# A change to a kernel

A Trainium2 kernel in Tile for eight cores. Each change is traced through the code before it is run; then its result is given, and at the end why.

## The inputs

From the reference program:

~~~python
D_MODEL = 2048
BATCH = 1
SEQ = 256
DEPTH = 1
SB_HEADS = 8
SB_HEAD_DIM = 128
SB_WIDTH = SB_HEADS * SB_HEAD_DIM
Q_BLOCK = 128
S5_WIDTH = 1024
S5_GROUP = 16
S5_GROUPS = S5_WIDTH // S5_GROUP
S5_STATE = 64
ML_HEADS = 4
ML_HEAD_DIM = 256
ML_WIDTH = ML_HEADS * ML_HEAD_DIM
ML_CHUNK = 64
ML_CONV = 4
N_GROUPS = 4
EXPERTS_PER_GROUP = 8
N_EXPERTS = N_GROUPS * EXPERTS_PER_GROUP
TOP_K = 2
EXPERT_FF = 256
EPS = 1e-6
IN_SIZES = (SB_WIDTH, SB_WIDTH, SB_WIDTH,
            S5_WIDTH,
            ML_WIDTH, ML_WIDTH, ML_WIDTH, ML_WIDTH,
            ML_HEADS, ML_HEADS,
            D_MODEL, D_MODEL, D_MODEL)
IN_COLS = sum(IN_SIZES)
kernel_name = "hybrid_sb_s5_mlstm_hmoe_adaln"
~~~

The reference program's inputs, by name, type and shape, before any split over the cores:

~~~text
x: bfloat16 [1, 256, 2048]
c: bfloat16 [1, 2048]
norm_mix_g: bfloat16 [1, 2048]
norm_moe_g: bfloat16 [1, 2048]
final_g: bfloat16 [2048]
w_ada: bfloat16 [1, 2048, 12288]
b_ada: bfloat16 [1, 12288]
w_in: bfloat16 [1, 2048, 14344]
ml_conv: bfloat16 [1, 4, 2048]
ml_i_bias: bfloat16 [1, 4]
ml_f_bias: bfloat16 [1, 4]
s5_lam_re: bfloat16 [1, 64, 64]
s5_lam_im: bfloat16 [1, 64, 64]
s5_log_dt: bfloat16 [1, 64]
s5_b_re: bfloat16 [1, 64, 64, 16]
s5_b_im: bfloat16 [1, 64, 64, 16]
s5_c_re: bfloat16 [1, 64, 16, 64]
s5_c_im: bfloat16 [1, 64, 16, 64]
s5_d: bfloat16 [1, 1024]
s5_w_glu: bfloat16 [1, 1024, 1024]
p_sb: bfloat16 [1, 1024, 2048]
p_s5: bfloat16 [1, 1024, 2048]
p_ml: bfloat16 [1, 1024, 2048]
w_out: bfloat16 [1, 2048, 2048]
moe_w_group: bfloat16 [1, 2048, 4]
moe_b_group: bfloat16 [1, 4]
moe_w_router: bfloat16 [1, 2048, 32]
moe_b_router: bfloat16 [1, 32]
moe_w1: bfloat16 [1, 32, 2048, 256]
moe_w3: bfloat16 [1, 32, 2048, 256]
moe_w2: bfloat16 [1, 32, 256, 2048]
~~~

## The kernel

This version passes the check below. Parts that the changes do not touch are left out, as marked.

~~~python
import numpy as np
import ml_dtypes
from concourse import mybir
import concourse.bass as bass
from concourse.replica_groups import get_cc_xor_peer_info
BF = mybir.dt.bfloat16
F32 = mybir.dt.float32
F16 = mybir.dt.float16
ACT = mybir.ActivationFunctionType
OP = mybir.AluOpType
AX = mybir.AxisListType
MAGIC = 12582912.0
TWO_PI = 6.283185307179586
D = 2048
EPS = 1e-6
CAP = 32
DBG = None
C8 = ("core_a", "core_b", "hbm")
GROUPS = [list(range(8))]
O_Q, O_K, O_V, O_U = 0, 1024, 2048, 3072
O_MQ, O_MK, O_MV, O_MO = 4096, 5120, 6144, 7168
O_IF, O_G = 8192, 8200
def input_shard_spec():
    return {
        "s5_lam_re": (None, C8, None),
        "s5_lam_im": (None, C8, None),
        "s5_log_dt": (None, C8),
        "s5_b_re": (None, C8, None, None),
        "s5_b_im": (None, C8, None, None),
        "s5_c_re": (None, C8, None, None),
        "s5_c_im": (None, C8, None, None),
        "s5_d": (None, C8),
        "s5_w_glu": (None, None, C8),
        "p_sb": (None, None, C8),
        "p_s5": (None, None, C8),
        "p_ml": (None, None, C8),
        "w_out": (None, None, C8),
        "norm_moe_g": (None, C8),
        "final_g": (C8,),
        "moe_w_group": (None, C8, None),
        "moe_w_router": (None, C8, None),
        "moe_w1": (None, C8, None, None),
        "moe_w3": (None, C8, None, None),
        "moe_w2": (None, C8, None, None),
    }
def kernel(tc, ins, outs):
    nc = tc.nc
    out = outs[0]
    V, S, P, T = nc.vector, nc.scalar, nc.gpsimd, nc.tensor
    SYNC = mybir.DependencyInfo(mybir.DependencyClass.Sync, mybir.DependencyReason.DATA)
    pid = nc.partition_id()
    head = pid // 2
    par = pid % 2
    opp = 1 - par
    sel_np = np.zeros((4, 8, 2, 128), np.float32)
    for h in range(4):
        sel_np[h, h, 0, :] = 1.0
        sel_np[h, 4 + h, 1, :] = 1.0
    sel_dram = nc.inline_tensor(sel_np.reshape(32, 256), name="selhead")
    p_ = np.arange(128)
    cb = np.zeros((128, 168), np.float32)
    cb[:, 0:128] = np.eye(128)
    cb[:, 128:136] = (p_[:, None] // 16) == np.arange(8)[None, :]
    for i in range(4):
        cb[:, 136 + i * 8:144 + i * 8] = (2 * i + p_[:, None] // 64) == np.arange(8)[None, :]
    cb_dram = nc.inline_tensor(cb.astype(ml_dtypes.bfloat16), name="cblob")
    bulk = []
    gates = []
    INFLIGHT = 1100000
    def wload(dst, src, eng=None):
        d = (eng or nc.sync).dma_start(out=dst, in_=src)
        size = 2
        for n_ in dst.shape:
            size *= n_
        out_ = size
        for old, bytes_ in reversed(bulk):
            out_ += bytes_
            if out_ > INFLIGHT:
                tc.add_manual_dep(d.ins, old.ins.name, SYNC, reason="throttle")
                break
        for g in gates:
            tc.add_manual_dep(d.ins, g.ins.name, SYNC, reason="gate")
        gates.clear()
        bulk.append((d, size))
        return d
    def wsplit(t, src, n, parts=4):
        for h_ in range(parts):
            a, b = h_ * n // parts, (h_ + 1) * n // parts
            wload(t[:, a:b], src[:, a:b])
    import contextlib
    es = contextlib.ExitStack()
    with es:
        es.enter_context(tc.manual_schedule())
        cpool = es.enter_context(tc.sbuf_pool(name="const", bufs=1))
        wpool = es.enter_context(tc.sbuf_pool(name="w", bufs=9))
        psum = es.enter_context(tc.psum_pool(name="ps", bufs=8))
        es_early = contextlib.ExitStack()
        epool = es_early.enter_context(tc.sbuf_pool(name="early", bufs=1))
        def ps(shape=(128, 512), dt=F32, name="ps"):
            return psum.tile(list(shape), dt, name=name, tag="ps")
        def wunit(name):
            return wpool.tile([128, 16, 256], BF, name=name, tag="w8")
        ones_bf = cpool.tile([128, 256], BF, name="ones_bf")
        P.memset(ones_bf[:], 1.0)
        blob = cpool.tile([128, 168], BF, name="blob")
        id_bf, mC, mB = blob[:, 0:128], blob[:, 128:136], blob[:, 136:168].rearrange("p (a b) -> p a b", a=4)
        cmask = cpool.tile([128, 384], BF, name="cmask")
        ustr = cpool.tile([128, 128], BF, name="ustr")
        negm = cpool.tile([128, 384], BF, name="negm")
        P.memset(negm[:], 0.0)
        ltri = cpool.tile([128, 128], F32, name="ltri")
        def tri(dst, src, sign, base, fill, n):
            P.affine_select(out=dst, in_=src, pattern=[[sign, n]], compare_op=OP.is_ge, fill=fill, base=base, channel_multiplier=-sign)
        neg_half = cpool.tile([128, 4], F32, name="neg_half")
        P.memset(neg_half[:], -0.5)
        vB = cpool.tile([64, 128], BF, name="vB")
        P.memset(vB[:], 0.0)
        ones_f = cpool.tile([128, 256], F32, name="ones_f")
        P.memset(ones_f[:], 1.0)
        id_f = cpool.tile([128, 128], F32, name="id_f")
        P.affine_select(out=id_f[:], in_=ones_f[:, 0:128], pattern=[[-1, 128]], compare_op=OP.is_equal, fill=0.0, base=0, channel_multiplier=1)
        iot = epool.tile([128, 256], F32, name="iot")
        P.iota(iot[:], pattern=[[1, 256]], base=0, channel_multiplier=0, allow_small_or_imprecise_dtypes=True)
        xq = epool.tile([128, 2, 260], F16, name="xq")
        P.memset(xq[:, :, 0:4], 0.0)
        cst = cpool.tile([16, 128], BF, name="cst")
# ... lines 127 to 129 left out
        vA = cpool.tile([24, 128], BF, name="vA")
        nc.scalar.dma_start(out=vA[0:16, :], in_=ins["norm_mix_g"][0, :].rearrange("(k q) -> k q", q=128))
        nc.scalar.dma_start(out=vA[16:24, :], in_=bada[0:4, bass.ds(pid * 2, 2), :])
        xs_ = epool.tile([128, 2, D], BF, name="x", tag="A8")
        for tt in range(2):
            wload(xs_[:, tt, :], ins["x"][0, tt * 128:(tt + 1) * 128, :])
        wada = ins["w_ada"][0].rearrange("(k p) (s c) -> s p k c", p=128, c=D)
        a1 = [wunit("ash"), wunit("asc")]
        for s in range(2):
            wsplit(a1[s], wada[s][:, :, bass.ds(pid * 256, 256)], 16)
        e1i = cpool.tile([128, 12], F32, name="e1i")
# ... lines 141 to 144 left out
        ldt = cpool.tile([4, 2], BF, name="ldt")
        nc.gpsimd.dma_start(out=ldt[:], in_=ins["s5_log_dt"][0, :].rearrange("(i g) -> i g", g=2))
        nc.gpsimd.dma_start(out=vB[32:40, :], in_=ins["ml_conv"][0].rearrange("j (b q) -> j b q", q=128)[:, bass.ds(par * 8 + head * 2, 2), :])
        bnat = [cpool.tile([128, 4, 16], BF, name="bre"), cpool.tile([128, 4, 16], BF, name="bim")]
        cnat = [cpool.tile([128, 64], BF, name="cre"), cpool.tile([128, 64], BF, name="cim")]
# ... lines 150 to 153 left out
        ss1 = cpool.tile([128, 2], F32, name="ss1")
        xnT = cpool.tile([128, 16, 256], F16, name="xnT", tag="X8")
        S.activation(xnT[:, 0:8, :].rearrange("p a b -> p (a b)"), xs_[:, 0, :], ACT.Square, accum_out=ss1[:, 0:1])
        V.scalar_tensor_tensor(xnT[:, 8:16, :].rearrange("p a b -> p (a b)"), xs_[:, 1, :], 1.0, xs_[:, 1, :], OP.mult, OP.mult, accum_out=ss1[:, 1:2])
        id_h = cpool.tile([128, 128], F16, name="id_h")
        V.tensor_copy(id_h[:], id_bf)
        cps = ps((128, 1024), BF, "cps")
        T.transpose(cps[:, 0:16], cst[:], id_bf[0:16, 0:16])
        cact = cpool.tile([128, 16], F16, name="cact")
        S.activation(cact[:], cps[:, 0:16], ACT.Silu)
        xsl = cpool.tile([128, 2, 256], BF, name="xsl")
        S.copy(xsl[:], xs_[:, :, bass.ds(pid * 256, 256)])
        T.transpose(cps[:, 64:88], vA[:], id_bf[0:24, 0:24])
        vecA = cpool.tile([128, 24], F32, name="vecA")
        V.tensor_copy(vecA[:], cps[:, 64:88])
        e1o = cpool.tile([128, 8, 12], F32, name="e1o")
        e2o = cpool.tile([128, 8, 256], F16, name="e2o", tag="E2O")
        y_2 = cpool.tile([128, 2, 8, 256], F16, name="y_2", tag="YA")
        y_sb, y_s5 = y_2[:, 0], y_2[:, 1]
        y_ml = cpool.tile([128, 8, 256], F16, name="y_ml")
        e4t = cpool.tile([128, 2, 8, 256], F16, name="e4o")
        e4o = [e4t[:, 0], e4t[:, 1]]
        e4s = cpool.tile([128, 8, 2], F32, name="e4s")
        xA = cpool.tile([128, 2, 256], F16, name="xA")
        xB = cpool.tile([128, 2, 256], F16, name="xB")
        xC = cpool.tile([128, 2, 512], F16, name="xC")
        xD = cpool.tile([128, 2, 256], F16, name="xD")
        cc1 = es.enter_context(contextlib.ExitStack())
        cc = cc1.enter_context(tc.collective(replica_groups=GROUPS, shared_outs=[e1o[:], e2o[:], y_2[:], y_ml[:], xA[:], xB[:], xC[:], xD[:], e4t[:], e4s[:]], sems=12))
        sm = list(cc.sems)
        def gather(dst, src, sem, pat="R p f -> S p R f"):
            inc = cc.remote_dma_broadcast_einops(dst, src, remote_sem=sem, repeat=pat)
            cc.wait_inc(sem, inc, acquire=[dst])
        def pair_send(dst, src, sem):
            incs = set()
            for arm in tc.SwitchCoreId([mybir.EngineType.Pool], n=128):
                to = get_cc_xor_peer_info(arm.logical, 1, node_id_4=arm.node_id_4)
                cc.remote_dma(dst[:, arm.logical % 2, :], src, remote_sem=sem, pid=to.peer_pid, routing_id=to.peer_routing_id, dma_engine_mask=to.peer_dma_mask)
                incs.add(bin(to.peer_dma_mask).count("1"))
            (inc,) = incs
            cc.wait_inc(sem, inc, acquire=[dst[:]])
        rs1 = cpool.tile([128, 2], F32, name="rs1")
        xn16 = cpool.tile([128, 2, D], F16, name="xn16", tag="T8")
        V.tensor_scalar(rs1[:], ss1[:], 1.0 / D, EPS, OP.mult, OP.add)
        P.tensor_tensor(rs1[:], rs1[:], neg_half[:, 0:2], OP.pow)
        ifb = cpool.tile([8, 1], BF, name="ifb")
        nc.gpsimd.dma_start(out=ifb[0:4, :], in_=ins["ml_i_bias"][0, :].rearrange("(a b) -> a b", b=1))
        nc.gpsimd.dma_start(out=ifb[4:8, :], in_=ins["ml_f_bias"][0, :].rearrange("(a b) -> a b", b=1))
        sel = cpool.tile([8, 2, 128], F32, name="sel")
        nc.gpsimd.dma_start(out=sel[:].rearrange("a b c -> a (b c)"), in_=sel_dram[bass.ds(head * 8, 8), :])
        for tt in range(2):
            V.tensor_scalar(xn16[:, tt, :], xs_[:, tt, :], rs1[:, tt:tt + 1], None, OP.mult)
        eps1 = ps(name="eps1")
        def matvec(s):
            for j in range(2):
                for k in range(16):
                    T.matmul(eps1[:, s * 2 + j:s * 2 + j + 1], lhsT=a1[s][:, k, j * 128:(j + 1) * 128], rhs=cact[:, k:k + 1], start=(k == 0), stop=(k == 15))
        matvec(0)
        def xtr(kq):
            xp = ps((128, 1024), F16, "xp")
            for k4 in range(4):
                k = kq * 4 + k4
                for tt in range(2):
                    T.transpose(xp[:, k4 * 256 + tt * 128:k4 * 256 + tt * 128 + 128], xn16[:, tt, k * 128:(k + 1) * 128], id_h[:])
            if kq % 2 == 0:
                V.tensor_copy(xnT[:, kq * 4:kq * 4 + 4, :].rearrange("p a b -> p (a b)"), xp[:])
            else:
                S.copy(xnT[:, kq * 4:kq * 4 + 4, :].rearrange("p a b -> p (a b)"), xp[:])
        xtr(0)
        vps = ps((128, 1024), BF, "vps")
        T.transpose(vps[:, 0:64], vB[:], id_bf[0:64, 0:64])
        vecB = cpool.tile([128, 64], F32, name="vecB")
        V.tensor_copy(vecB[:], vps[:, 0:64])
        dtr = cpool.tile([4, 2, 64], F32, name="dtr")
        V.tensor_copy(dtr[:], ldt[:].unsqueeze(2).to_broadcast([4, 2, 64]))
        dps = ps(name="dps")
        T.transpose(dps[:, 0:4], dtr[:].rearrange("a b c -> a (b c)"), id_f[0:4, 0:4])
        dts = cpool.tile([128, 4], F32, name="dts")
        S.activation(dts[:], dps[:, 0:4], ACT.Exp)
        sv = cpool.tile([128, 24, 4], F32, name="sv")
        def c4(i):
            return sv[:, i, :]
        lre, lim = vecB[:, 1:5], vecB[:, 5:9]
        A_, PH, N_, HF, TA, T1, EM1, RR, SH, SB_, EB, NRE, NIM, DEN, RDEN, CR, CI, TMP, TMP2, CB = range(20)
        V.tensor_tensor(c4(A_), lre, dts[:], OP.mult)
        V.tensor_tensor(c4(PH), lim, dts[:], OP.mult)
        V.tensor_scalar(c4(PH), c4(PH), 1.0 / TWO_PI, None, OP.mult)
        V.tensor_scalar(c4(N_), c4(PH), MAGIC, MAGIC, OP.add, OP.subtract)
        V.tensor_tensor(c4(PH), c4(PH), c4(N_), OP.subtract)
        S.activation(c4(TA), c4(A_), ACT.Tanh, scale=0.5)
        S.activation(c4(SH), c4(PH), ACT.Sin, scale=TWO_PI / 2)
        S.activation(c4(SB_), c4(PH), ACT.Sin, scale=TWO_PI)
        xtr(1)
        matvec(1)
        e1_ready = V.tensor_tensor(e1i[:, 0:4], eps1[:, 0:4], vecA[:, 16:20], OP.add)
        gather(e1o[:], e1i[:], sm[0])
        for kq in (2, 3):
            xtr(kq)
        dgc = epool.tile([128, 8, 128], BF, name="dgc", tag="A4")
        for j in range(4):
            for r in range(2):
                P.tensor_scalar(dgc[:, r * 4 + j, :], id_bf, vecB[:, 32 + j * 2 + r:33 + j * 2 + r], None, OP.mult)
        win = ins["w_in"][0].rearrange("(k p) c -> p k c", p=128)
        def wl256(t, off, idx):
            wsplit(t, win[:, :, bass.ds(idx * 256 + off, 256)], 16)
        w_a, w_b, w_c, w_d = wunit("w_a"), wunit("w_b"), wunit("w_c"), wunit("w_d")
        w_g = [wunit(f"w_g{b}") for b in range(3)]
        wl256(w_a, O_U, par * 16 + head)
        wqk = win[:, :, bass.ds((par * 4 + head) * 256 + O_Q, 256)]
        wload(w_b[:, 0:4], wqk[:, 0:4])
        gates.append(e1_ready)
        for h_ in range(1, 4):
            wload(w_b[:, h_ * 4:h_ * 4 + 4], wqk[:, h_ * 4:h_ * 4 + 4])
        wl256(w_c, O_MQ, par * 4 + head)
        wl256(w_d, O_V, par * 16 + head)
        wl256(w_g[0], O_G, pid)
        wglu = epool.tile([128, 8, 128], BF, name="wglu")
        wload(wglu[:], ins["s5_w_glu"][0].rearrange("(r p) c -> p r c", p=128))
        for b in (1, 2):
            wl256(w_g[b], O_G + b * D, pid)
        wpa = cpool.tile([128, 2, 8, 256], BF, name="wpa", tag="WA")
        wpm = cpool.tile([128, 8, 256], BF, name="wpm", tag="WM")
        wp = [wpa[:, 0], wpa[:, 1], wpm[:]]
        for nm, t_ in (("p_sb", wp[0]), ("p_s5", wp[1]), ("p_ml", wp[2])):
            wsplit(t_, ins[nm][0].rearrange("(r p) c -> p r c", p=128), 8, 2)
        a2 = {}
        def wlada(q):
            a2[q] = wunit(f"ada{q}")
            wsplit(a2[q], wada[q][:, :, bass.ds(pid * 256, 256)], 16)
        wlada(3)
        wlada(2)
        wlada(4)
        wlada(5)
        wo = wunit("wo")
        wsplit(wo, ins["w_out"][0].rearrange("(k p) c -> p k c", p=128), 16)
        bg = cpool.tile([128, 3, 256], F32, name="bg")
        rows = cpool.tile([1, 5, 256], BF, name="rows")
        badaw = ins["b_ada"][0, :].rearrange("(o s c) -> o s c", o=1, s=6)
        for i, s in enumerate((2, 4, 5)):
            nc.gpsimd.dma_start(out=rows[:, i, :], in_=badaw[:, s, bass.ds(pid * 256, 256)])
        nc.gpsimd.dma_start(out=rows[:, 3, :], in_=ins["norm_moe_g"][0:1, :])
        nc.gpsimd.dma_start(out=rows[:, 4, :], in_=ins["final_g"][:].rearrange("(o c) -> o c", o=1))
        gng = cpool.tile([128, 2, 256], BF, name="gng")
        brt = cpool.tile([128, 36], BF, name="brt")
        nc.gpsimd.dma_start(out=brt[:, 0:4], in_=ins["moe_b_group"][0, :].partition_broadcast(128))
        nc.gpsimd.dma_start(out=brt[:, 4:36], in_=ins["moe_b_router"][0, :].partition_broadcast(128))
        wrb = cpool.tile([128, 2, 36], BF, name="wrb")
        nc.gpsimd.dma_start(out=wrb[:, :, 0:4], in_=ins["moe_w_group"][0].rearrange("(j p) e -> p j e", p=128))
        nc.gpsimd.dma_start(out=wrb[:, :, 4:36], in_=ins["moe_w_router"][0].rearrange("(j p) e -> p j e", p=128))
        Asc = cpool.tile([128, 16], F32, name="Asc")
        Ash = cpool.tile([128, 16], F32, name="Ash")
        V.scalar_tensor_tensor(Asc[:].rearrange("p (r j) -> p r j", j=2), e1o[:, :, 2:4], 1.0, vecA[:, 0:16].rearrange("p (r j) -> p r j", j=2), OP.add, OP.mult)
        V.tensor_copy(Ash[:].rearrange("p (r j) -> p r j", j=2), e1o[:, :, 0:2])
        hT = epool.tile([128, 16, 256], F16, name="hT", tag="A8")
        for k in range(16):
            if k % 3 == 2:
                S.activation(hT[:, k, :], xnT[:, k, :], ACT.Identity, bias=Ash[:, k:k + 1], scale=Asc[:, k:k + 1])
            else:
                V.tensor_scalar(hT[:, k, :], xnT[:, k, :], Asc[:, k:k + 1], Ash[:, k:k + 1], OP.mult, OP.add)
        def projT(dst, w):
            for k in range(16):
                T.matmul(dst, lhsT=w(k), rhs=hT[:, k, :], start=(k == 0), stop=(k == 15))
        def proj2(w, dst, snd, sem):
            pp2 = ps(name="pp2")
            for r in range(2):
                projT(pp2[:, r * 256:(r + 1) * 256], lambda k: w[:, k, r * 128:(r + 1) * 128])
            pv = pp2[:].rearrange("p (c t) -> p c t", c=2)
            S.copy(snd[:], pv[:, bass.ds(opp, 1), :])
            S.copy(dst[:, bass.ds(par, 1), :], pv[:, bass.ds(par, 1), :])
            pair_send(dst, snd[:, 0, :], sem)
        sA = epool.tile([128, 1, 256], F16, name="sA")
        sB = epool.tile([128, 1, 256], F16, name="sB")
        sC = epool.tile([128, 512], F16, name="sC")
        sD = epool.tile([128, 2, 128], F16, name="sD")
        proj2(w_a, xA, sA, sm[5])
        uT = xA[:, 0, :]
        angrnd = cpool.tile([128, 2, 4, 256], F32, name="angrnd", tag="T8")
        ang, rnd = angrnd[:, 0], angrnd[:, 1]
        cosT = epool.tile([128, 4, 256], F16, name="cosT")
        sinT = epool.tile([128, 4, 256], F16, name="sinT")
        V.tensor_tensor(ang, iot[:].unsqueeze(1).to_broadcast([128, 4, 256]), c4(PH).unsqueeze(2).to_broadcast([128, 4, 256]), OP.mult)
        V.tensor_scalar(rnd, ang, MAGIC, MAGIC, OP.add, OP.subtract)
        V.tensor_tensor(rnd, ang, rnd, OP.subtract)
        S.activation(sinT[:], rnd, ACT.Sin, scale=TWO_PI)
        S.activation(ang, rnd, ACT.Sin, scale=TWO_PI / 2)
        S.activation(ang, ang, ACT.Square, scale=2.0 ** 0.5)
        proj2(w_b, xB, sB, sm[6])
        V.tensor_scalar(c4(T1), c4(TA), -1.0, 1.0, OP.mult, OP.add)
        V.reciprocal(c4(T1), c4(T1))
# ... lines 343 to 360 left out
        bb = cpool.tile([128, 2, 4, 16], F32, name="bb")
        btmp = cpool.tile([128, 4, 16], F32, name="btmp")
        def bc(i):
            return c4(i).unsqueeze(2).to_broadcast([128, 4, 16])
# ... lines 365 to 370 left out
        bexp = epool.tile([128, 2, 4, 8, 16], BF, name="bexp", tag="D2")
        for ri in range(2):
            V.tensor_tensor(bexp[:, ri], bb[:, ri].unsqueeze(2).to_broadcast([128, 4, 8, 16]), mB.unsqueeze(3).to_broadcast([128, 4, 8, 16]), OP.mult)
        cexp = epool.tile([128, 2, 8, 64], BF, name="cexp", tag="E2")
        for ri in range(2):
            V.tensor_tensor(cexp[:, ri], cnat[ri][:].unsqueeze(1).to_broadcast([128, 8, 64]), mC.unsqueeze(2).to_broadcast([128, 8, 64]), OP.mult)
        Bm = epool.tile([128, 2, 4, 128], BF, name="Bm")
# ... lines 378 to 383 left out
        Cm = epool.tile([128, 3, 4, 128], BF, name="Cm")
# ... lines 385 to 393 left out
        bu = [epool.tile([128, 4, 256], F16, name="bur"), epool.tile([128, 4, 256], F16, name="bui")]
        for ri in range(2):
            for h2 in range(2):
                bp = ps(name="bp")
                for q in range(2):
                    T.matmul(bp[:, q * 256:(q + 1) * 256], lhsT=Bm[:, ri, h2 * 2 + q, :], rhs=uT, start=True, stop=True)
                S.copy(bu[ri][:, h2 * 2:h2 * 2 + 2, :].rearrange("p a b -> p (a b)"), bp[:])
        cv = cps2[:].rearrange("p (r i c) -> p r i c", r=2, i=4)
        dgD = cpool.tile([128, 128], BF, name="dgD")
        S.copy(Cm[:, 0], cv[:, 0])
        S.mul(Cm[:, 1], cv[:, 0], -1.0)
        S.mul(Cm[:, 2], cv[:, 1], -1.0)
        S.mul(dgD[:], id_bf, vecB[:, 0:1])
        mp = ps(name="mp")
        for r in range(2):
            projT(mp[:, r * 256:(r + 1) * 256], lambda k: w_c[:, k, r * 128:(r + 1) * 128])
        S.copy(xq[:, :, 4:260], mp[:].rearrange("p (a b) -> p a b", a=2))
        ifs = cpool.tile([8, 256], F32, name="ifs")
        ifb_f = cpool.tile([8, 1], F32, name="ifb_f")
        V.tensor_copy(ifb_f[:], ifb[:])
        V.tensor_scalar(ifs[:], ifp[0:8, 0:256], ifb_f[:], None, OP.add)
        t03 = cpool.tile([128, 4, 4, 256], F16, name="s5t", tag="T8")
# ... lines 416 to 428 left out
        zr = epool.tile([128, 4, 256], F16, name="zr", tag="D2")
        zi = epool.tile([128, 4, 256], F16, name="zi", tag="E2")
        def scan(dst, src, i):
            V.tensor_tensor_scan(dst[:, i, :], c4(RR)[:, i:i + 1].to_broadcast([128, 256]), src[:, i, :], 0.0, OP.mult, OP.add)
        scan(zr, t0, 0)
        scan(zr, t0, 1)
        cbc = cpool.tile([128, 16, 128], F16, name="cbc", tag="Q4")
        P.tensor_copy(cbc[:], cact[:].unsqueeze(2).to_broadcast([128, 16, 128]))
        zps = ps(name="zps")
        T.matmul(zps[:, 0:256], lhsT=xB[:, 1, 0:128], rhs=xB[:, 0, :], start=True, stop=True)
        T.matmul(zps[:, 256:384], lhsT=xB[:, 1, 128:256], rhs=xB[:, 0, 128:256], start=True, stop=True)
        zm = epool.tile([128, 384], F32, name="zm")
        V.scalar_tensor_tensor(zm[:], zps[:, 0:384], 128.0 ** -0.5, negm[:], OP.mult, OP.add)
        sp = epool.tile([128, 384], F32, name="sp")
        V.scalar_tensor_tensor(sp[:], zm[:], -1.0, zm[:], OP.mult, OP.min)
        S.activation(sp[:], sp[:], ACT.Exp)
        ib = ps(name="ib")
        T.matmul(ib[:, 0:256], lhsT=sel[:, 0, :], rhs=ifs[:], start=True, stop=True)
        T.matmul(ib[:, 256:512], lhsT=sel[:, 1, :], rhs=ifs[:], start=True, stop=True)
        cp = ps(name="cp")
        for r in range(2):
            for j in range(4):
                T.matmul(cp[:, r * 256:(r + 1) * 256], lhsT=dgc[:, r * 4 + j, :], rhs=xq[:, r, 1 + j:257 + j], start=(j == 0), stop=(j == 3))
        cth = epool.tile([128, 512], F16, name="cth")
        S.activation(cth[:], cp[:], ACT.Tanh, scale=0.5)
        lf = epool.tile([128, 256], F32, name="lf")
        le = epool.tile([128, 256], F32, name="le")
        fpre = epool.tile([128, 256], F32, name="fpre")
        V.tensor_copy(fpre[:], ib[:, 256:512])
        V.scalar_tensor_tensor(lf[:], fpre[:], -1.0, fpre[:], OP.mult, OP.min)
        S.activation(le[:], lf[:], ACT.Exp)
        scan(zr, t0, 2)
        V.scalar_tensor_tensor(sC[:], cth[:], 1.0, cp[:], OP.add, OP.mult)
        V.tensor_copy(xC[:, bass.ds(par, 1), :], sC[:].unsqueeze(1))
        pair_send(xC, sC[:], sm[7])
        qkT = xC[:].rearrange("p s (r t) -> p (s r) t", r=2)
        scan(zr, t0, 3)
        for i in range(4):
            scan(zi, t2, i)
        S.activation(sp[:], sp[:], ACT.Ln, bias=1.0)
        V.scalar_tensor_tensor(sp[:], zm[:], 0.0, sp[:], OP.max, OP.add)
        S.activation(le[:], le[:], ACT.Ln, bias=1.0)
        V.scalar_tensor_tensor(lf[:], ib[:, 256:512], 0.0, le[:], OP.min, OP.subtract)
        vps3 = ps(name="vps3")
        for tt in range(2):
            for k in range(16):
                T.matmul(vps3[:, tt * 256:(tt + 1) * 256], lhsT=hT[:, k, tt * 128:(tt + 1) * 128], rhs=w_d[:, k, :], start=(k == 0), stop=(k == 15))
        vv = vps3[:].rearrange("p (t c) -> p t c", t=2)
        S.copy(sD[:], vv[:, :, bass.ds(opp * 128, 128)])
        S.copy(xD[:].rearrange("p s (t c) -> p s t c", t=2)[:, bass.ds(par, 1)], vv[:, :, bass.ds(par * 128, 128)].unsqueeze(1))
        pair_send(xD, sD[:].rearrange("p t c -> p (t c)"), sm[8])
        vsb = xD[:, 0, :].rearrange("p (t c) -> p t c", t=2)
        vml = xD[:, 1, :].rearrange("p (t c) -> p t c", t=2)
        pr = [bu[0][:], bu[1][:], t1, t3]
        V.tensor_tensor(pr[0], zr[:], cosT[:], OP.mult)
        V.tensor_tensor(pr[1], zi[:], sinT[:], OP.mult)
        V.tensor_tensor(pr[2], zr[:], sinT[:], OP.mult)
        P.tensor_tensor(pr[3], zi[:], cosT[:], OP.mult)
        gth = cpool.tile([128, 3, 512], F16, name="gth")
        gp_ = {}
        def gate(b, r):
            if r == 0:
                gp_[b] = ps(name="gp")
            projT(gp_[b][:, r * 256:(r + 1) * 256], lambda k: w_g[b][:, k, r * 128:(r + 1) * 128])
            if r == 1:
                S.activation(gth[:, b, :], gp_[b][:], ACT.Tanh, scale=0.5)
        gate(0, 0)
        rps = ps(name="rps")
        T.matmul(rps[:, 0:256], lhsT=ltri[:], rhs=sp[:, 0:256], start=True, stop=False)
        T.matmul(rps[:, 128:256], lhsT=ones_f[:, 0:128], rhs=sp[:, 256:384], start=False, stop=True)
        T.matmul(rps[:, 256:384], lhsT=ltri[:], rhs=sp[:, 256:384], start=True, stop=True)
        yps = ps(name="yps")
        T.matmul(yps[:, 0:256], lhsT=dgD[:], rhs=uT, start=True, stop=False)
        for q in range(4):
            for i in range(4):
                T.matmul(yps[:, 0:256], lhsT=Cm[:, (0, 1, 2, 2)[q], i, :], rhs=pr[q][:, i, :], start=False, stop=(q == 3 and i == 3))
        yg = cpool.tile([128, 256], F16, name="yg")
        S.activation(yg[:], yps[:, 0:256], ACT.Gelu_apprx_tanh)
        gather(e2o[:], yg[:], sm[1])
        th = epool.tile([128, 256], F32, name="th")
        S.activation(th[:], xA[:, 1, :], ACT.Tanh, scale=0.5)
        V.tensor_tensor(zm[:], zm[:], rps[:, 0:384], OP.subtract)
        wsb = epool.tile([128, 384], F16, name="wsb")
        S.activation(wsb[:], zm[:], ACT.Exp)
        gate(0, 1)
        Bc = epool.tile([128, 256], F32, name="Bc")
        V.tensor_tensor_scan(Bc[:], ones_f[:], lf[:], 0.0, OP.mult, OP.add)
        aa = epool.tile([128, 256], F32, name="aa")
        V.tensor_tensor(aa[:], ib[:, 0:256], Bc[:], OP.subtract)
        Mx = epool.tile([128, 256], F32, name="Mx")
        V.tensor_tensor_scan(Mx[:], aa[:], aa[:], 0.0, OP.max, OP.max)
        en = epool.tile([128, 256], F32, name="en")
        V.tensor_tensor(en[:], Bc[:], Mx[:], OP.add)
        S.activation(en[:], en[:], ACT.Exp, scale=-1.0)
        ap_ = cpool.tile([128, 2], F32, name="ap_")
        jnk = epool.tile([128, 128], F32, name="jnk")
        for b in range(2):
            V.scalar_tensor_tensor(jnk[:], aa[:, b * 128:(b + 1) * 128], 1.0, id_f[:], OP.mult, OP.mult, accum_out=ap_[:, b:b + 1])
        dT = epool.tile([128, 384], F32, name="dT")
        V.tensor_scalar(dT[:, 0:256], Mx[:], ap_[:, 0:1], 0.0, OP.subtract, OP.max)
        V.tensor_scalar(dT[:, 256:384], Mx[:, 128:256], ap_[:, 1:2], 0.0, OP.subtract, OP.max)
        dTb = epool.tile([128, 384], F16, name="dTb")
        S.activation(dTb[:], dT[:], ACT.Exp, scale=-1.0)
        V.tensor_tensor(dTb[:], dTb[:], cmask[:], OP.mult)
        scp = ps(name="scp")
        for r in range(2):
            T.matmul(scp[:, 0:256], lhsT=qkT[:, 2 + r, 0:128], rhs=qkT[:, r, :], start=(r == 0), stop=(r == 1))
        for r in range(2):
            T.matmul(scp[:, 256:384], lhsT=qkT[:, 2 + r, 128:256], rhs=qkT[:, r, 128:256], start=(r == 0), stop=(r == 1))
        wml = epool.tile([128, 384], F16, name="wml")
        V.scalar_tensor_tensor(wml[:], scp[:, 0:384], 1.0 / 4096.0, dTb[:], OP.mult, OP.mult)
        gate(1, 0)
        ysp = ps(name="ysp")
        T.matmul(ysp[:, 0:256], lhsT=vsb[:, 0, :], rhs=wsb[:, 0:256], start=True, stop=False)
        T.matmul(ysp[:, 128:256], lhsT=vsb[:, 1, :], rhs=wsb[:, 256:384], start=False, stop=True)
        yso = cpool.tile([128, 256], F16, name="yso")
        V.tensor_copy(yso[:], ysp[:, 0:256])
        gather(y_sb, yso[:], sm[3])
        gate(1, 1)
        ndp = ps(name="ndp")
        T.matmul(ndp[:, 0:256], lhsT=vml[:, 0, :], rhs=wml[:, 0:256], start=True, stop=False)
        T.matmul(ndp[:, 128:256], lhsT=vml[:, 1, :], rhs=wml[:, 256:384], start=False, stop=True)
        T.matmul(ndp[:, 256:512], lhsT=ones_bf[:, 0:128], rhs=wml[:, 0:256], start=True, stop=False)
        T.matmul(ndp[:, 384:512], lhsT=ones_bf[:, 0:128], rhs=wml[:, 256:384], start=False, stop=True)
        gps = ps(name="gps")
        for r in range(8):
            T.matmul(gps[:, 0:256], lhsT=wglu[:, r, :], rhs=e2o[:, r, :], start=(r == 0), stop=(r == 7))
        th2 = epool.tile([128, 256], F32, name="th2")
        S.activation(th2[:], gps[:, 0:256], ACT.Tanh, scale=0.5)
        V.tensor_scalar(th2[:], th2[:], 0.5, 0.5, OP.mult, OP.add)
        y5o = cpool.tile([128, 256], F16, name="y5o")
        V.tensor_tensor(y5o[:], yg[:], th2[:], OP.mult)
        gather(y_s5, y5o[:], sm[4])
        gate(2, 0)
        gate(2, 1)
        V.tensor_scalar(th[:], th[:], 0.5, 0.5, OP.mult, OP.add)
        V.tensor_scalar(en[:], en[:], 1.0 / 64.0, None, OP.mult)
        V.scalar_tensor_tensor(en[:], ndp[:, 256:512], -1.0, en[:], OP.mult, OP.max)
        V.tensor_tensor(en[:], ndp[:, 256:512], en[:], OP.max)
        V.tensor_tensor(th[:], ndp[:, 0:256], th[:], OP.mult)
        ymo = cpool.tile([128, 256], F16, name="ymo")
        V.reciprocal(en[:], en[:])
        V.tensor_tensor(ymo[:], th[:], en[:], OP.mult)
        gather(y_ml[:], ymo[:], sm[2])
        def adavec(i, w):
            ap2 = ps(name="ap2")
            for k in range(16):
                T.matmul(ap2[:, 0:256], lhsT=cbc[:, k, :], rhs=w[:, k, :], start=(k == 0), stop=False)
            T.matmul(ap2[:, 0:256], lhsT=ones_bf[0:1, 0:128], rhs=rows[:, i, :], start=False, stop=True)
            if i == 0:
                V.tensor_scalar(bg[:, i, :], ap2[:, 0:256], 0.5, None, OP.mult)
            elif i == 1:
                V.scalar_tensor_tensor(bg[:, i, :], ap2[:, 0:256], 1.0, gng[:, 0, :], OP.add, OP.mult)
            else:
                S.copy(bg[:, i, :], ap2[:, 0:256])
        sh2p = ps(name="sh2p")
        for j in range(2):
            for k in range(16):
                T.matmul(sh2p[:, j:j + 1], lhsT=a2[3][:, k, j * 128:(j + 1) * 128], rhs=cact[:, k:k + 1], start=(k == 0), stop=(k == 15))
        sh2l = cpool.tile([128, 2], F32, name="sh2l")
        V.tensor_tensor(sh2l[:], sh2p[:, 0:2], vecA[:, 22:24], OP.add)
        es_early.close()
        lpool = es.enter_context(tc.sbuf_pool(name="late", bufs=1, reuse_waits="tile"))
        iosl = lpool.tile([128, CAP], F32, name="iosl")
        P.iota(iosl[:], pattern=[[1, CAP]], base=0, channel_multiplier=0, allow_small_or_imprecise_dtypes=True)
        w1t, w3t, w2t = [], [], []
        for e in range(4):
            for nm, lst in (("moe_w1", w1t), ("moe_w3", w3t)):
                t_ = wunit(f"{nm}{e}") if e < 3 else cpool.tile([128, 16, 256], BF, name=f"{nm}{e}", tag="WA" if nm == "moe_w1" else "YA")
                wsplit(t_, ins[nm][0, e].rearrange("(k p) f -> p k f", p=128), 16)
                lst.append(t_)
        macc = lpool.tile([128, 512], F32, name="macc", tag="N2")
        mtmp = lpool.tile([128, 512], F32, name="mtmp", tag="O2")
        e4i = [lpool.tile([128, 256], F16, name="e4i0"), lpool.tile([128, 256], F16, name="e4i1")]
        gather(e4s[:], sh2l[:], sm[9])
        wrf = lpool.tile([128, 2, 36], F32, name="wrf")
        V.tensor_copy(wrf[:], wrb[:])
        shl = lpool.tile([128, 2, 128], F32, name="shl")
        V.tensor_copy(shl[:], sh2l[:].unsqueeze(2).to_broadcast([128, 2, 128]))
        gnp = ps(name="gnp")
        T.matmul(gnp[:], lhsT=ones_bf[0:1, 0:128], rhs=rows[:, 3:5, :].rearrange("p a b -> p (a b)"), start=True, stop=True)
        S.copy(gng[:].rearrange("p a b -> p (a b)"), gnp[:])
        adavec(0, a2[2])
        for n_, (b, yb) in enumerate(((0, y_sb), (1, y_s5))):
            mp = ps(name="mgp")
            for j in range(2):
                for r in range(8):
                    T.matmul(mp[:, j * 256:(j + 1) * 256], lhsT=wp[b][:, r, j * 128:(j + 1) * 128], rhs=yb[:, r, :], start=(r == 0), stop=(r == 7))
            dst = macc if n_ == 0 else mtmp
            V.scalar_tensor_tensor(dst[:], gth[:, b, :], 1.0, mp[:], OP.add, OP.mult)
            if n_ == 1:
                V.tensor_tensor(macc[:], macc[:], mtmp[:], OP.add)
        e5f = lpool.tile([128, 110], F32, name="e5f")
        rp2 = ps(name="rp2")
# ... lines 623 to 625 left out
        for th_ in range(2):
# ... lines 627 to 632 left out
            V.tensor_tensor(e4i[th_][:].rearrange("p (j t) -> p j t", j=2), half, macc[:].rearrange("p (j t) -> p j t", j=2)[:, :, th_ * 128:(th_ + 1) * 128], OP.add)
            gather(e4o[th_], e4i[th_][:], sm[10 + th_])
        cc1.close()
        e5b = cpool.tile([128, 8, 512], F16, name="e5b", tag="T8")
        e5a = cpool.tile([128, 8, 110], F32, name="e5a", tag="E2O")
        cc2 = contextlib.ExitStack()
        cc = cc2.enter_context(tc.collective(replica_groups=GROUPS, shared_outs=[e5a[:], e5b[:]], sems=2))
        sm = list(cc.sems)
        def gather(dst, src, sem, pat="R p f -> S p R f"):
            inc = cc.remote_dma_broadcast_einops(dst, src, remote_sem=sem, repeat=pat)
            cc.wait_inc(sem, inc, acquire=[dst])
        adavec(1, a2[4])
        x2 = lpool.tile([128, 2, 256], F32, name="x2")
        xsf = lpool.tile([128, 2, 256], F32, name="xsf", tag="N2")
        e5ib = lpool.tile([128, 512], F16, name="e5ib")
        sq = lpool.tile([128, 256], F32, name="sq")
        for tt in range(2):
# ... lines 650 to 657 left out
            S.activation(sq[:], x2[:, tt, :], ACT.Square, accum_out=e5f[:, tt * 37 + 36:tt * 37 + 37])
            S.copy(e5ib[:, tt * 256:(tt + 1) * 256], xsf[:, tt, :])
        sh2 = lpool.tile([128, 16], F32, name="sh2")
        V.tensor_copy(sh2[:].rearrange("p (r j) -> p r j", j=2), e4s[:])
        xsT = lpool.tile([128, 2, 256], F32, name="xsT", tag="O2")
# ... lines 663 to 668 left out
        for tt in range(2):
            for j in range(2):
                T.matmul(rp[:, tt * 64:tt * 64 + 36], lhsT=xsT[:, j, tt * 128:(tt + 1) * 128], rhs=wrf[:, j, :], start=(j == 0), stop=(j == 1))
            V.tensor_copy(e5f[:, tt * 37:tt * 37 + 36], rp[:, tt * 64:tt * 64 + 36])
        gather(e5a[:], e5f[:], sm[0])
        gather(e5b[:], e5ib[:], sm[1])
        adavec(2, a2[5])
        for e in range(4):
            t_ = wpool.tile([128, 2, D], BF, name=f"moew2{e}", tag="w8") if e < 3 else cpool.tile([128, 2, D], BF, name="moew23", tag="X8")
            for hh in range(2):
                for ch in range(2):
                    wload(t_[:, hh, ch * 1024:(ch + 1) * 1024], ins["moe_w2"][0, e, hh * 128:(hh + 1) * 128, ch * 1024:(ch + 1) * 1024])
            w2t.append(t_)
        rt = lpool.tile([128, 110], F32, name="rt")
        V.tensor_reduce(rt[:], e5a[:].rearrange("p r f -> p f r"), AX.X, OP.add)
        rr = lpool.tile([128, 2], F32, name="rr")
# ... lines 685 to 687 left out
        bias = lpool.tile([128, 36], F32, name="bias")
        V.tensor_tensor(bias[:], rt[:, 74:110], brt[:], OP.add)
        lg = lpool.tile([128, 2, 36], F32, name="lg")
        for tt in range(2):
            V.scalar_tensor_tensor(lg[:, tt, :], rtv[:, tt, 0:36], rr[:, tt:tt + 1], bias[:], OP.mult, OP.add)
        el = lpool.tile([128, 2, 8], F32, name="el")
        V.tensor_copy(el[:], lg[:, :, bass.ds(head * 8 + 4, 8)])
        gl = lpool.tile([128, 2, 1], F32, name="gl")
        V.tensor_copy(gl[:], lg[:, :, bass.ds(head, 1)])
        gm = lpool.tile([128, 2, 1], F32, name="gm")
        V.tensor_reduce(gm[:], lg[:, :, 0:4], AX.X, OP.max)
        isg = lpool.tile([128, 2, 1], F32, name="isg")
        V.tensor_tensor(isg[:], gl[:], gm[:], OP.is_equal)
        m1 = lpool.tile([128, 2, 1], F32, name="m1")
        V.tensor_reduce(m1[:], el[:], AX.X, OP.max)
        eq = lpool.tile([128, 2, 8], F32, name="eq")
        V.tensor_tensor(eq[:], el[:], m1[:].to_broadcast([128, 2, 8]), OP.is_equal)
        e2_ = lpool.tile([128, 2, 8], F32, name="e2_")
        V.scalar_tensor_tensor(e2_[:], eq[:], -1e30, el[:], OP.mult, OP.add)
        m2 = lpool.tile([128, 2, 1], F32, name="m2")
        V.tensor_reduce(m2[:], e2_[:], AX.X, OP.max)
        msk = lpool.tile([128, 2, 8], F32, name="msk")
# ... lines 710 to 712 left out
        s4 = lpool.tile([128, 2, 4], F32, name="s4")
        s4b = lpool.tile([128, 2, 4], BF, name="s4b")
        V.tensor_copy(s4b[:], msk[:, :, bass.ds(sub, 4)])
        V.tensor_copy(s4[:], msk[:, :, bass.ds(sub, 4)])
        al = lpool.tile([128, 3, 2, 4, 8], F32, name="al")
        am = lpool.tile([128, 3, 2, 4], F32, name="am")
        mskb = lpool.tile([128, 2, 32], BF, name="mskb")
        cmax = lpool.tile([1, 1], F32, name="cmax")
        cnt = lpool.tile([1, 1], mybir.dt.int32, name="cnt")
        def bc8(i):
            return am[:, i].unsqueeze(3).to_broadcast([128, 2, 4, 8])
# ... lines 724 to 737 left out
        ge = lpool.tile([128, 2, 4], F32, name="ge")
        gs = lpool.tile([128, 2, 1], F32, name="gs")
        ex = lpool.tile([128, 2, 8], F32, name="ex")
        d2 = lpool.tile([128, 2, 1], F32, name="d2")
        g4 = lpool.tile([128, 2, 4], F32, name="g4")
# ... lines 743 to 756 left out
        e6o = [cpool.tile([128, 8, 256], F16, name="e6o0", tag="Q4"), cpool.tile([128, 8, 256], F16, name="e6o1", tag="WM")]
        e7o = [lpool.tile([128, 8, 129], F32, name="e7o0"), lpool.tile([128, 8, 129], F32, name="e7o1")]
        e7i = [lpool.tile([128, 129], F32, name="e7i0"), lpool.tile([128, 129], F32, name="e7i1")]
        cc3 = contextlib.ExitStack()
        cc = cc3.enter_context(tc.collective(replica_groups=GROUPS, shared_outs=[e6o[0][:], e6o[1][:], e7o[0][:], e7o[1][:]], sems=4))
        sm = list(cc.sems)
        def gather(dst, src, sem, pat="R p f -> S p R f"):
            inc = cc.remote_dma_broadcast_einops(dst, src, remote_sem=sem, repeat=pat)
            cc.wait_inc(sem, inc, acquire=[dst])
        pp = ps(name="pp")
        T.matmul(pp[:, 0:4], lhsT=ustr[:], rhs=s4b[:, 0, :], start=True, stop=True)
        T.matmul(pp[:, 4:8], lhsT=ustr[:], rhs=s4b[:, 1, :], start=True, stop=False)
        T.matmul(pp[:, 4:8], lhsT=ones_bf[:, 0:128], rhs=s4b[:, 0, :], start=False, stop=True)
        pos = lpool.tile([128, 8], F32, name="pos")
        V.tensor_copy(pos[:], pp[:, 0:8])
        rsel = lpool.tile([128, 2, 4], F32, name="rsel")
# ... lines 773 to 775 left out
        Sg = lpool.tile([128, 8, CAP], F16, name="Sg")
        Sc = lpool.tile([128, 8, CAP], F16, name="Sc")
        seq = lpool.tile([128, 8, CAP], F32, name="seq")
        hg = lpool.tile([128, 16, 128], F16, name="hg")
        Gm = lpool.tile([128, 256], F16, name="Gm")
        hid = lpool.tile([128, 4, 2, CAP], F16, name="hid")
        sil = lpool.tile([128, 4, 2, CAP], F16, name="sil")
        ye = lpool.tile([128, D], F16, name="ye")
        e6i = [lpool.tile([128, 8, 256], F16, name="e6i0", tag="M4"), lpool.tile([128, 8, 256], F16, name="e6i1", tag="P4")]
        def moe_pass(first):
# ... lines 786 to 802 left out
            for tt in range(2):
                T.transpose(gtp[:, tt * 128:tt * 128 + 128], Sc[:, tt * 4:tt * 4 + 4, :].rearrange("p a b -> p (a b)"), id_h[:])
            for e in range(4):
                if first and e == 1:
# ... lines 807 to 821 left out
            for ch in range(4):
                if ch % 2 == 0:
                    V.tensor_copy(ye[:, ch * 512:(ch + 1) * 512], yps4[ch][:])
                else:
                    S.copy(ye[:, ch * 512:(ch + 1) * 512], yps4[ch][:])
            for tt in range(2):
                for ch in range(4):
                    mo = ps(name="mo")
                    T.matmul(mo[:], lhsT=Gm[:, tt * 128:(tt + 1) * 128], rhs=ye[:, ch * 512:(ch + 1) * 512], start=True, stop=True)
                    dst = e6i[tt][:, ch * 2:ch * 2 + 2, :]
                    src = mo[:].rearrange("p (a b) -> p a b", a=2)
# ... lines 833 to 836 left out
                    else:
                        S.copy(dst, src)
        moe_pass(True)
        wps = ps(name="wps")
        for _ in range(8):
            T.matmul(wps[:], lhsT=Gm[:, 0:128], rhs=ye[:, 0:512], start=True, stop=True)
        eps8 = lpool.tile([128, 8], F32, name="eps8")
        P.memset(eps8[:], EPS / 8)
        j8 = lpool.tile([128, 8], F32, name="j8")
        x3 = lpool.tile([128, 2, 256], F32, name="x3")
        s7 = lpool.tile([128, 2], F32, name="s7")
        fo = cpool.tile([128, 2, 8, 256], BF, name="fo", tag="e4o")
        def finish(cc, sm):
            for tt in range(2):
                inc = cc.remote_dma_broadcast_einops(e6o[tt][:], e6i[tt][:], remote_sem=sm[tt], rearrange="R p S f -> S p R f")
                cc.wait_inc(sm[tt], inc, acquire=[e6o[tt][:]])
            for tt in range(2):
                e7f = e7i[tt][:, 128:129]
                fs = ps(name="fs")
                for r in range(8):
                    T.matmul(fs[:, 0:256], lhsT=id_h[:], rhs=e6o[tt][:, r, :], start=(r == 0), stop=(r == 7))
                V.tensor_tensor(x3[:, tt, :], fs[:, 0:256], bg[:, 2, :], OP.mult)
                V.tensor_tensor(x3[:, tt, :], x3[:, tt, :], x2[:, tt, :], OP.add)
                S.activation(sq[:], x3[:, tt, :], ACT.Square, scale=D ** -0.5, accum_out=e7f)
                V.tensor_tensor(e7i[tt][:, 0:128].bitcast(F16), x3[:, tt, :], gng[:, 1, :], OP.mult)
                inc = cc.remote_dma_broadcast_einops(e7o[tt][:], e7i[tt][:], remote_sem=sm[2 + tt], repeat="R p f -> S p R f")
                cc.wait_inc(sm[2 + tt], inc, acquire=[e7o[tt][:]])
            for tt in range(2):
                V.scalar_tensor_tensor(j8[:], e7o[tt][:, :, 128], 1.0, eps8[:], OP.mult, OP.add, accum_out=s7[:, tt:tt + 1])
# ... lines 866 to 869 left out
        FSO = [e6o[0][:], e6o[1][:], e7o[0][:], e7o[1][:]]
        finish(cc, sm)
        cc3.close()
        n_tok = nc.values_load(cnt[:], min_val=0, max_val=256)
        with tc.If(n_tok > CAP):
            with tc.For_i(0, 256 // CAP - 1):
                V.tensor_scalar(pos[:], pos[:], float(CAP), None, OP.subtract)
                moe_pass(False)
            with tc.collective(replica_groups=GROUPS, shared_outs=FSO, sems=4) as cc:
                finish(cc, list(cc.sems))
~~~

## The check

Each version is built for the chip and then run in the instruction-level simulator with its race detector on. The run must end, and the outputs must be finite and agree with the reference within bounds. A version can fail by a data race, a semaphore race, a deadlock, NaN or inf, wrong values, a read of memory that it has not written, or a refusal by the build. The simulator fills memory that was never written with NaN and refuses most reads of bytes that still belong to an earlier tile. Tile gives a tile its slot at its first write; tiles of one tag take their slots in the order in which the code first writes them, while other ready work may be reordered; a deadlock over slots is found when the kernel is built. The race detector takes semaphore waits and drains, with what follows from them, as order. Queue order serves between TensorE's matmuls and transposes, except in the row-tile case below; on another engine it does not order a compute instruction's write after an earlier compute instruction's read, whatever the distance. It also counts as data races, when nothing orders them, two engines on one PSUM bank and 32-partition quadrant, reads included; two matmuls from different row tiles of one tiling mode into one bank and quadrant; and two Pool instructions in which different Q7 cores both read or both write the same 16 partitions, the cores being counted from each operand's start partition. A wait on an engine's compute instruction covers its earlier compute instructions. Most reads of SBUF or PSUM bytes last written under another tensor's name are refused, padding included.

## Change 1, to the kernel above

~~~diff
--- before.py
+++ after.py
@@ -30,7 +30,7 @@
         "s5_c_re": (None, C8, None, None),
         "s5_c_im": (None, C8, None, None),
         "s5_d": (None, C8),
-        "s5_w_glu": (None, None, C8),
+        "s5_w_glu": (None, C8, None),
         "p_sb": (None, None, C8),
         "p_s5": (None, None, C8),
         "p_ml": (None, None, C8),
@@ -268,7 +268,7 @@
         wl256(w_d, O_V, par * 16 + head)
         wl256(w_g[0], O_G, pid)
         wglu = epool.tile([128, 8, 128], BF, name="wglu")
-        wload(wglu[:], ins["s5_w_glu"][0].rearrange("(r p) c -> p r c", p=128))
+        wload(wglu[:].rearrange("p s c -> p (s c)"), ins["s5_w_glu"][0])
         for b in (1, 2):
             wl256(w_g[b], O_G + b * D, pid)
         wpa = cpool.tile([128, 2, 8, 256], BF, name="wpa", tag="WA")
@@ -504,7 +504,14 @@
                 T.matmul(yps[:, 0:256], lhsT=Cm[:, (0, 1, 2, 2)[q], i, :], rhs=pr[q][:, i, :], start=False, stop=(q == 3 and i == 3))
         yg = cpool.tile([128, 256], F16, name="yg")
         S.activation(yg[:], yps[:, 0:256], ACT.Gelu_apprx_tanh)
-        gather(e2o[:], yg[:], sm[1])
+        e2i = epool.tile([128, 8, 256], F16, name="e2i")
+        for q in range(4):
+            gq = ps(name="gq")
+            for s in range(2):
+                T.matmul(gq[:, s * 256:(s + 1) * 256], lhsT=wglu[:, q * 2 + s, :], rhs=yg[:], start=True, stop=True)
+            S.copy(e2i[:, q * 2:q * 2 + 2, :].rearrange("p a b -> p (a b)"), gq[:])
+        inc2 = cc.remote_dma_broadcast_einops(e2o[:], e2i[:], remote_sem=sm[1], rearrange="R p S f -> S p R f")
+        cc.wait_inc(sm[1], inc2, acquire=[e2o[:]])
         th = epool.tile([128, 256], F32, name="th")
         S.activation(th[:], xA[:, 1, :], ACT.Tanh, scale=0.5)
         V.tensor_tensor(zm[:], zm[:], rps[:, 0:384], OP.subtract)
@@ -552,7 +559,7 @@
         T.matmul(ndp[:, 384:512], lhsT=ones_bf[:, 0:128], rhs=wml[:, 256:384], start=False, stop=True)
         gps = ps(name="gps")
         for r in range(8):
-            T.matmul(gps[:, 0:256], lhsT=wglu[:, r, :], rhs=e2o[:, r, :], start=(r == 0), stop=(r == 7))
+            T.matmul(gps[:, 0:256], lhsT=id_h[:], rhs=e2o[:, r, :], start=(r == 0), stop=(r == 7))
         th2 = epool.tile([128, 256], F32, name="th2")
         S.activation(th2[:], gps[:, 0:256], ACT.Tanh, scale=0.5)
         V.tensor_scalar(th2[:], th2[:], 0.5, 0.5, OP.mult, OP.add)
~~~

### Trace

1. The hunks, in order.
 - `input_shard_spec`: `"s5_w_glu"` moves from `(None, None, C8)` to `(None, C8, None)`. The core's shard goes from [1024, 128] to [128, 1024].
 - `wload(wglu...)`: one DMA, seen as [128, 1024], from `ins["s5_w_glu"][0]`.
 - After `yg`: the gather of `yg` into `e2o` goes. A new tile `e2i` appears in `epool`, [128, 8, 256] F16. Four `gq` tiles of PSUM tag `ps`, eight matmuls and four `S.copy` are added, then an exchange on `sm[1]` with pattern `R p S f -> S p R f` into `e2o`.
 - `gps` loop: `lhsT` becomes `id_h[:]`; `rhs=e2o[:, r, :]` stays.

2. Shapes of the weight load. `wglu` is [128, 8, 128] BF, so `rearrange("p s c -> p (s c)")` gives [128, 1024]. The source `[0]` of a [1, 128, 1024] shard is [128, 1024]. `wload` computes 128·1024·2 = 262144 bytes, the same as 128·8·128·2 before, so the `INFLIGHT` throttle picks the same older DMA. This closes.

3. Is the arithmetic still the same sum? Before, `wglu[p, r, c]` held W[128r+p, own column c], and the result was sum over r, p of W · y_r[p]. Now `wglu[p, s, c]` holds W[own row p, 128s+c]. For q=0: s=0 uses `wglu[:, 0, :]` into columns 0:256, s=1 uses `wglu[:, 1, :]` into 256:512. For q=3: blocks 6 and 7. The copy puts `gq` into `e2i[:, 2q:2q+2, :]`, so `e2i[:, s, :]` is this core's partial for core s. The exchange hands block s to core s, slot R, and eight identity matmuls add the slots. Row shard index and column shard index are both the C8 index, which is also the index that slot r of the old `e2o` stood for. Values agree apart from F16 rounding of the partials.

4. Operand legality. `lhsT` BF with `rhs` F16 occurred already in `lhsT=wglu[:, r, :], rhs=e2o[:, r, :]`. `id_h` with F16 is a matched pair, [128,128], written by `V.tensor_copy(id_h[:], id_bf)`. Each matmul writes 256 fp32, half a bank. The second `start=True` in a `gq` bank clears bits and not data, as the Trainium skill's PSUM page states, and neither half accumulates further. `S.copy` reads PSUM and writes F16 into SBUF, where the 4-byte rule does not apply. Closed.

5. The exchange. `finish` makes the same call on [128, 8, 256] F16 tiles with `remote_sem=sm[tt]` and `wait_inc(sm[tt], inc, acquire=...)`. Here `cc` is still cc1's object, `e2o[:]` is in its `shared_outs`, and `sm[1]` is used by nobody else in cc1. The removed gather takes its wait with it; the new `cc.wait_inc(sm[1], inc2, acquire=[e2o[:]])` replaces it, before the `gps` read. All eight blocks of `e2i` are written before the send. No second increment can meet that wait.

6. Do four more `ps` tiles deadlock? At the point of `gq`, live banks are `ib` (read later by `aa`), `gp_[0]` (finished by `gate(0, 1)`), `rps` (read by the `zm` subtraction) and `yps` (until `yg`). That is 4 of 8, and each `gq` is released by its own `S.copy`. Suppose instead that slots rotate strictly: taking `zps` as position 0, the order is ib 1, cp 2, vps3 3, gp 4, rps 5, yps 6, gq 7 to 10. Position 9 would then want `ib`'s slot and wait for `aa` on VectorE. `aa` needs `Bc`, `lf` and `ib`, and `lf` needs `le`, whose `S.activation(le[:], le[:], ACT.Ln, bias=1.0)` stands before `gq`. The VectorE work before `aa` is the `zm` subtraction, which needs only `rps`. Nothing there needs `gq`, so no cycle arises in either reading.

7. Names reused by the loops: `q` and `s` are rebound, but `matvec(s)` and `wlada(q)` take them as parameters, and later loops rebind them. Closed.

8. Space: `e2i` costs 8·256·2 = 4096 bytes per partition, under its own name, in `epool` with `bufs=1`. The Trainium skill's SBUF page gives 224 KiB less 16 KiB of DMA scratch, 208 KiB = 212992 bytes. Is there room? The printed tiles are added, rounded to 32 bytes.
 `wpool`: 9 · 8192 = 73728.
 `cpool`, tags taken once:
 - up to `ss1`: ones_bf 512, blob 352, cmask 768, ustr 256, negm 768, ltri 512, neg_half 32, vB 256, ones_f 1024, id_f 512, cst 256, vA 256, e1i 64, ldt 32, bnat 256, cnat 256, ss1 32 = 6144.
 - X8 8192, id_h 256, cact 32, xsl 1024, vecA 96, e1o 384, E2O 4096, YA 8192, y_ml 4096, e4o 8192, e4s 64, xA to xD 5120: running 45888.
 - rs1 32, T8 8192, ifb 32, sel 1024, vecB 256, dtr 512, dts 32, sv 384: 56352.
 - WA 8192, WM 4096, bg 3072, rows 2560, gng 1024, brt 96, wrb 160, Asc and Ash 128: 75680.
 - bb and btmp 768, dgD 256, ifs 1024, ifb_f 32, Q4 4096, gth 3072, ap_ 32, yg, yso, y5o, ymo 2048, sh2l 32: 87040.

9. `epool` before the change: iot 1024, xq 1056, A8 8192, dgc 2048, wglu 2048, sA and sB 1024, sC 1024, sD 512, cosT and sinT 4096, D2 2048, E2 2048, Bm 2048, Cm 3072, bur and bui 4096, zm and sp 3072, cth 1024, lf, le, fpre 3072, th 1024, wsb 768, Bc, aa, Mx, en 4096, jnk 512, dT 1536, dTb 768, wml 768, th2 1024 = 52000.
 All three: 73728 + 87040 + 52000 = 212768. That leaves about 224 bytes of about 208 KiB for the passing kernel, before any tile in the left-out lines. With `e2i`: 216864, which is 3872 bytes over.

10. Could something give those bytes back? `wglu` keeps 2048. `e2o` keeps its 4096 in tag E2O, since `e2o = cpool.tile(... tag="E2O")` is untouched. `e2i` names no tag, so it shares nothing with D2, E2 or A8. `es_early.close()` stands far below, and `lpool` opens only after it, so the early pool's peak coexists with all of `cpool` and `wpool`. Left-out lines can only add to the sum. Dropping the 32-byte rounding would save well under 1 KiB. The total therefore does not fit 208 KiB.

11. Weighing. The data path, exchange, semaphore and PSUM slots all close. The one fault found is space: the new early tile asks for 4096 bytes where about 224 remain, independent of schedule and met while the kernel is built. What remains uncertain is the exact limit of the allocator, which the Trainium skill gives as approximately 208 KiB. The forecast is a refusal by the build for lack of SBUF. Were the limit higher by 4 KiB, the riskiest access would be the read of `e2o` by `gps`, closed by `cc.wait_inc(sm[1], inc2, acquire=[e2o[:]])`.

Verdict before the run: the build refuses it (chance of passing: 14 in 100).

### Result

The version was refused by the build.

~~~text
ValueError: Not enough space for pool "early" with 54.78125 kb per partition, max_allocated=0 in MemoryType.SB. There was 50.84375 kb per partition left
Pool allocated at kernel.py:111
~~~

## Trying a fix

Steps 8 to 10 found it: `e2i` adds 4096 bytes to pool "early", making 54.78125 kb against 50.84375 left, 3.9375 over. A repair must house `e2i` in existing space; tag X8 holds 8192 bytes, and printed reads of `xnT` end with `hT`, long before `e2i`.

~~~diff
--- before.py
+++ after.py
@@ -505,5 +505,5 @@
         yg = cpool.tile([128, 256], F16, name="yg")
         S.activation(yg[:], yps[:, 0:256], ACT.Gelu_apprx_tanh)
-        e2i = epool.tile([128, 8, 256], F16, name="e2i")
+        e2i = cpool.tile([128, 8, 256], F16, name="e2i", tag="X8")
         for q in range(4):
             gq = ps(name="gq")
~~~

Pool "early" returns to 52000 bytes, 50.78125 kb, under the 50.84375 left, and `cpool` does not grow because `e2i` is smaller than X8's slot. The new risks are a left-out read of `xnT` after `hT`, and `moew23`, whose load now waits for the send of `e2i`; that send needs nothing later, so no cycle. The exchange itself is still unrun, though it matches the call in `finish`. Passing is likely. Chance of passing: 86 in 100.

The patched version passed the check.

The run confirms that `e2i` fits in X8's slot and that the exchange with partial products agrees with the reference; the patched version was not run on a chip. The patch cures the fault and keeps the whole change. The try's "must" is too strict: freeing at least 4032 bytes elsewhere in the open pools would also have met the limit. It gives up a little freedom: the first load of `moew23` now follows the send of `e2i`, not only the reads of `xnT`. The printed code shows no other place to mend.

## Why change 1 failed

The rule that decides the case comes from the message: a pool's tags must fit together in what the other open pools leave. `e2i` had a tag of its own in a pool with `bufs=1`, and nothing that change 1 removes frees space, since `wglu` and the E2O slot keep their sizes. Before the change, a slack of 64 bytes in `early` protected these lines.

On a chip. The build refuses this version, so no program exists and nothing reaches a chip.

The trace in hindsight. The forecast was right, for the right cause. Steps 8 to 10 decided it, and the printed `epool` sum of 52000 bytes agrees exactly with the message.

Step 11's "about 224 remain" is false: 52064 − 52000 = 64. Step 9's 224 and 3872 are counted from 212992; by the message the overrun was 4032 bytes.

The message gives what was left for `early`, not the allocator's limit, so it does not by itself settle step 11's doubt about that limit. A limit of about 208 KiB fits it: 52064 + 160768 = 212832. The left-out lines are not printed, so this stays an inference. The passing run of the patched version bears out steps 3 to 6 on the values, the exchange and the PSUM slots.

To carry over. When a change gives a pool a tile under a new tag, or enlarges the largest tile of a tag, add up that pool and the pools open beside it in bytes per partition, each tag at its largest tile times `bufs`. Check also whether an existing tag of at least that size is already dead at that point.
